# A change to a kernel

A Trainium2 kernel in Tile. Each change is traced through the code before it is run; then its result is given, and at the end why.

## The inputs

From the reference program:

~~~python
D_MODEL = 1024
BATCH = 1
SEQ = 128
DEPTH = 2
DEC_BATCH = 1
DEC_SEQ = 256
PAST_LEN = 128
GRID_W = 64
HEAD_DIM = 64
BRANCH_W = 512
N_BRANCH = 3
SSD_HEADS = 8
SSD_HEAD_DIM = 64
SSD_INNER = SSD_HEADS * SSD_HEAD_DIM
SSD_GROUPS = 2
SSD_STATE = 64
SSD_BC = SSD_GROUPS * SSD_STATE
SSD_CHUNK = 128
CONV_W = 5
CONV_CH = SSD_INNER + 2 * SSD_BC
NA_HEADS = 8
NA_ROWS = 8
NA_COLS = 16
NA_SLAB = 2 * NA_COLS
GQA_HEADS = 8
GQA_KV_HEADS = 2
ROPE_THETA = 10000.0
Q_BLOCK = 128
PEER_HEADS = 8
PEER_KEYS = 128
PEER_EXPERTS = PEER_KEYS * PEER_KEYS
PEER_QDIM = 256
PEER_TOPK = 16
PEER_TOK_BLOCK = 128
DN_ALPHA = (2 * DEPTH) ** 0.25
DN_BETA = (8 * DEPTH) ** -0.25
EPS = 1e-6
IN_SIZES = (SSD_INNER, SSD_INNER, SSD_BC, SSD_BC, 2 * SSD_HEADS,
            NA_HEADS * HEAD_DIM, NA_HEADS * HEAD_DIM, NA_HEADS * HEAD_DIM,
            GQA_HEADS * HEAD_DIM, GQA_KV_HEADS * HEAD_DIM, GQA_KV_HEADS * HEAD_DIM,
            N_BRANCH * D_MODEL)
IN_COLS = sum(IN_SIZES)
~~~

The reference program's inputs, by name, type and shape:

~~~text
x_prompt: float32 [1, 128, 1024]
x_sample: float32 [1, 256, 1024]
cache_na_k: float32 [1, 2, 128, 8, 64]
cache_na_v: float32 [1, 2, 128, 8, 64]
cache_gqa_k: float32 [1, 2, 128, 2, 64]
cache_gqa_v: float32 [1, 2, 128, 2, 64]
state_ssd: float32 [1, 2, 2, 8, 64, 64]
c: float32 [1, 1024]
c_ctx: float32 [1024]
w_mod: float32 [2, 1024, 6144]
b_mod: float32 [2, 6144]
w_in: float32 [2, 1024, 6672]
conv_w: float32 [2, 5, 768]
conv_b: float32 [2, 768]
ssd_a_log: float32 [2, 2, 8]
ssd_dt_bias: float32 [2, 2, 8]
ssd_d: float32 [2, 8]
ssd_norm_g: float32 [2, 512]
na_rpb: float32 [2, 8, 15, 31]
gqa_q_norm: float32 [2, 64]
gqa_k_norm: float32 [2, 64]
w_branch: float32 [2, 3, 512, 1024]
w_out: float32 [2, 1024, 1024]
ln1_g: float32 [2, 1024]
ln1_b: float32 [2, 1024]
ln2_g: float32 [2, 1024]
ln2_b: float32 [2, 1024]
peer_wq: float32 [2, 1024, 2048]
peer_keys: float32 [2, 8, 2, 128, 128]
peer_u: float32 [2, 16384, 1024]
peer_v: float32 [2, 16384, 1024]
~~~

## The kernel

This version passes the check below. Parts that the changes do not touch are left out, as marked.

~~~python
import math
from contextlib import ExitStack
import numpy as np
import concourse.bass as bass
import concourse.tile as tile
from concourse import mybir
from concourse._compat import with_exitstack
F32 = mybir.dt.float32
F32R = mybir.dt.float32r
F16 = mybir.dt.float16
I32 = mybir.dt.int32
U32 = mybir.dt.uint32
AF = mybir.ActivationFunctionType
ALU = mybir.AluOpType
AX = mybir.AxisListType
D = 1024
KD = 8
NP, NS, NTOK = 128, 256, 384
DEPTH = 2
IN_COLS = 6672
HD = 64
NEXP = 16384
TOPK = 16
EPS = 1e-6
ALPHA = (2 * DEPTH) ** 0.25
NEG = -1.0e30
RINT = 12582912.0
GSC = 4096.0
RAWC = 1024
N_RAW = 8
N_PROW = 5
LAG = 36
TB = 16
W_RATE = 2
N_PRE = (14, 18)
N_EXP = (10, 16)
P_TAIL = 5
N_FILL = (48, 32)
N_AFF = 640
P_AFF = 512
G_STT = 3
N_WQ = 2
N_U = 3
EQ_G = 0
N_OH = 1
N_GS = 0
U_R = {}
N_PSC = 8
CE_G = 0
S_NORM = 512
MOD_V = 1
N_FIRST = 3
P_END = 6
N_LAST = 2
C_ID = 0
C_TU = 128
C_TL = 256
C_MU = 384
C_ML = 512
C_CM = 640
C_IO = 704
C_COS = 832
C_SIN = 960
C_SEL = 1088
C_J = 1090
C_P = 1218
C_N = 1268
# ... lines 68 to 80 left out
    t[:, C_CM:C_CM + 64] = np.where((kc >= st) & (kc < st + 16), 0.0, NEG)
    t[:, C_IO:C_IO + 128] = i[None]
    inv = (1.0 / (np.float32(10000.0) ** (np.arange(0, 32, 2, dtype=np.float32) / np.float32(32)))).astype(np.float32)
    for qt in range(2):
        tok = qt * 128 + i
        for half, pos in ((0, tok // 64), (1, tok % 64)):
            ang = (pos.astype(np.float32)[:, None] * inv).astype(np.float64)
            co, si = np.cos(ang), np.sin(ang)
            b = qt * 64 + half * 32
            t[:, C_COS + b:C_COS + b + 16] = co
            t[:, C_COS + b + 16:C_COS + b + 32] = co
            t[:, C_SIN + b:C_SIN + b + 16] = -si
            t[:, C_SIN + b + 16:C_SIN + b + 32] = si
    t[:, C_SEL] = i % 32 == 0
    t[:, C_SEL + 1] = i % 32 == 1
    t[i, C_J + (i // 64) * 64 + 63 - c] = 1.0
    t[:, C_P:C_P + NCAND] = np.array(CPOS)
    return t
UNITS = [((0, 0, 0, 4), (0, 1, 0, 4)), ((0, 0, 4, 4), (0, 1, 4, 4))]
PARTS = [(0, 2), (0, 3), (0, 4), (1, 0), (1, 1), (0, 5), (1, 2), (1, 3), (1, 4), (1, 5)]
CAND = []
_o = 0
for _i in range(8):
    _n = 16 // (_i + 1)
    CAND.append((_i, _o, _n))
    _o += _n
NCAND = _o + 8
CLS, CEND, CPOS = [], [], []
for _q in range(4):
    _rows = {}
    for _a in range(16):
        _b0, _b1 = 4 * _q // (_a + 1), (4 * _q + 4) // (_a + 1)
        if _b1 > _b0:
            _rows[_a] = (_b0, _b1)
    _a = 0
    while _a < 16:
        if _a in _rows:
            _n = 1
            while _rows[_a][1] - _rows[_a][0] == 1 and _rows.get(_a + _n) == _rows[_a]:
                _n += 1
            _b0, _b1 = _rows[_a]
            CLS.append((_a, _n, _b0, _b1 - _b0))
            for _i in range(_n):
                for _j in range(_b0, _b1):
                    CPOS.append(CAND[_a + _i][1] + _j if _a + _i < 8 else NCAND - 16 + _a + _i)
            _a += _n
        else:
            _a += 1
    CEND.append(len(CPOS))
assert sorted(CPOS) == list(range(NCAND))
class PsumTags:
    def __init__(self, p, bufs):
        self.p, self.bufs = p, bufs
    def tile(self, shape, dt, name, tag):
        return self.p.tile(shape, dt, name=name, tag=tag, bufs=self.bufs[tag])
@with_exitstack
def hybrid_step(ctx: ExitStack, tc: tile.TileContext, A, O):
    nc = tc.nc
    V, S, T, G = nc.vector, nc.scalar, nc.tensor, nc.gpsimd
    dma = nc.sync.dma_start
    PSM = bass.MemoryType.PSUM
    def AP(src, off, dims):
        return bass.AP(tensor=src.tensor, offset=src.offset + off, ap=dims)
    uid = [0]
    def pool(stack, name, bufs=1, **kw):
        uid[0] += 1
        if "space" not in kw or kw["space"] == PSM:
            kw["reuse_waits"] = "tile"
        return stack.enter_context(tc.tile_pool(name=f"{name}{uid[0]}", bufs=bufs, **kw))
    def mk(p, shape, tag, dt=F32, bufs=None):
        uid[0] += 1
        kw = {} if bufs is None else {"bufs": bufs}
        return p.tile(shape, dt, name=f"{tag}_{uid[0]}", tag=tag, **kw)
    outer = pool(ctx, "outer")
    wst = pool(ctx, "wst", bufs=N_RAW)
    drm = pool(ctx, "drm", space=bass.MemoryType.DRAM)
    cst = mk(outer, [128, C_N], "cst")
    dma(out=cst, in_=A["const_table"])
    ident = cst[:, C_ID:C_ID + 128]
    triU = cst[:, C_TU:C_TU + 128]
    triL = cst[:, C_TL:C_TL + 128]
    maskU = cst[:, C_MU:C_MU + 128]
    maskL = cst[:, C_ML:C_ML + 128]
    colm = cst[:, C_CM:C_CM + 64]
    iota = cst[:, C_IO:C_IO + 128]
    flip = cst[:, C_J:C_J + 128]
    sel = cst[:, C_SEL:C_SEL + 2]
    cpos = cst[:, C_P:C_P + NCAND]
    ones = mk(outer, [128, 128], "ones")
    V.memset(ones, 1.0)
    eps = mk(outer, [128, 1], "eps")
    V.memset(eps, EPS)
    x = mk(outer, [128, 3, D], "x")
    dma(out=x[:, 0, :], in_=A["x_prompt"][0])
    dma(out=x[:, 1:3, :], in_=A["x_sample"][0].rearrange("(t p) d -> p t d", p=128))
    mcol = {(l, part): mk(outer, [128, KD, 2], f"mcol{l}{part}") for l in range(DEPTH) for part in range(6)}
    cond_rows, cond_drop = [None], [None]
    condT = mk(outer, [128, KD, 32], "condT")
    bmT = mk(outer, [128, DEPTH, 48], "bmT")
    def load_w(src, k=KD):
        t = mk(wst, [128, RAWC], "w")
        n = src.shape[-1]
        dma(out=t[:, :n], in_=src)
        return t[:, :n].rearrange("p (k n) -> p k n", k=k)
    def load_k(src):
        t = [load_w(src[j], 4) for j in range(2)]
        return [t[k // 4][:, k % 4, :] for k in range(KD)]
    def split(src, sp, kind, bufs, e=V):
        sh = list(src.shape)
        hi = mk(sp, sh, kind + "h", dt=F32R, bufs=bufs)
        S.copy(hi, src)
        lo = mk(sp, sh, kind + "l", dt=F32R, bufs=bufs)
        e.tensor_tensor(lo, src, hi.bitcast(F32), op=ALU.subtract)
        return hi, lo
    spool = [None]
    fill_n, first = [0], [0]
    def cond_prep(sp, ps1):
        cond = mk(sp, [128, 16], "cond")
        dma(out=cond, in_=A["cond"])
        dma(out=bmT, in_=A["b_mod"])
        V.memset(condT, 0.0)
        th = mk(sp, [128, 16], "cth")
        S.activation(th, cond, AF.Tanh, scale=0.5)
        cc = mk(sp, [128, 16], "cc")
        S.activation(cc, cond, AF.Copy, scale=0.5)
        V.scalar_tensor_tensor(condT[:, :, 0:2].rearrange("p k c -> p c k"), th.rearrange("p (c k) -> p c k", c=2), 1.0,
                               cc.rearrange("p (c k) -> p c k", c=2), op0=ALU.add, op1=ALU.mult)
        for part in (1, 4):
            b = bmT[:, :, part * KD:(part + 1) * KD]
            V.tensor_scalar(b, b, 1.0, None, op0=ALU.add)
    def adaln_unit(u, ps1, tags):
        ps = mk(ps1, [128, 512], tags[0])
        for k in range(KD):
            w = mk(wst, [128, RAWC], "w")
            dma(out=w, in_=A["w_mod"][u, k])
            for q in range(4):
                T.matmul(ps[32 * q:32 * q + 32, :256], condT[:, k, :], w[:, q * 256:(q + 1) * 256], start=(k == 0), stop=(k == KD - 1), tile_position=(0, 32 * q))
        mp = mk(outer, [128, 256], "modp")
        S.copy(mp, ps[:, :256])
        yield
        pt = mk(ps1, [128, 512], tags[1])
        for a in range(2):
            T.transpose(pt[:, a * 128:(a + 1) * 128], mp[:, a * 128:(a + 1) * 128], ident)
        pv = pt[:, :256].rearrange("p (a q m) -> p q a m", a=2, q=4)
        j = 0
        for l, part, k0, n in UNITS[u]:
            for c in range(2):
                V.tensor_tensor(mcol[l, part][:, k0:k0 + n, c].rearrange("p (q a) -> p q a", a=2), pv[:, j // 2:(j + n) // 2, :, c],
                                bmT[:, l, part * KD + k0:part * KD + k0 + n].rearrange("p (q a) -> p q a", a=2), op=ALU.add)
            j += n
    todo = [0, 1]
    begun = []
    def adaln(n, ps1, tags, flush=False):
        for _ in range(min(n, len(todo))):
            u = adaln_unit(todo.pop(0), ps1, tags)
            next(u)
            begun.append(u)
            if len(begun) > 1:
                next(begun.pop(0), None)
        while flush and begun:
            next(begun.pop(0), None)
    dots = [(l, part, k) for l, part in PARTS for k in range(KD)]
    def cond_begin(sp):
        cond_rows[0] = mk(sp, [128, 2, D], "condr")
        cond_drop[0] = mk(sp, [128, D], "condd", dt=F16)
        for c, name in enumerate(("c_ctx", "c")):
            r = cond_rows[0][:, c]
            dma(out=r, in_=AP(A[name], 0, [[0, 128], [1, D]]))
            S.activation(cond_drop[0], r, AF.Tanh, scale=0.5)
            V.scalar_tensor_tensor(r, cond_drop[0], 1.0, r, op0=ALU.add, op1=ALU.mult)
    def adaln_dots(n):
        for _ in range(min(n, len(dots))):
            l, part, k = dots.pop(0)
            w = mk(wst, [128, RAWC], "w")
            dma(out=w, in_=A["w_modT"][PARTS.index((l, part)), k])
            m = mcol[l, part]
            for c in range(2):
                V.scalar_tensor_tensor(cond_drop[0], w, 0.5, cond_rows[0][:, c], op0=ALU.mult, op1=ALU.mult, accum_out=m[:, k, c:c + 1])
            if k == KD - 1:
                V.tensor_tensor(m, m, bmT[:, l, part * KD:(part + 1) * KD][:, :, None].to_broadcast([128, KD, 2]), op=ALU.add)
    def mod_rows(l, part, j, dst, ps1, tag, scale=1.0):
        for hb in range(2):
            ps = mk(ps1, [128, 512], tag)
            for a in range(4):
                T.matmul(ps[:, a * 128:(a + 1) * 128], mcol[l, part][:, hb * 4 + a, j:j + 1].to_broadcast([128, 128]), ident,
                         start=True, stop=True)
            S.activation(dst[:, hb * 512:(hb + 1) * 512], ps, AF.Copy, scale=scale)
    def ln_scale(st, sp):
        mv = mk(sp, [128, 2], "bnmv", bufs=2)
        V.bn_aggr(mv, st)
        sd = mk(sp, [128, 1], "bnsd", bufs=2)
        S.activation(sd, mv[:, 1:2], AF.Sqrt, bias=eps)
        rs = mk(sp, [128, 1], "bnrs", bufs=2)
        V.reciprocal(rs, sd)
        nm = mk(sp, [128, 1], "bnnm", bufs=2)
        V.scalar_tensor_tensor(nm, mv[:, 0:1], -1.0, rs, op0=ALU.mult, op1=ALU.mult)
        return mv, rs, nm
    def normed(dst, src, st, sp, cols=512):
        mv, rs, nm = ln_scale(st, sp)
        if cols > 0:
            V.tensor_scalar(dst[:, 0:cols], src[:, 0:cols], mv[:, 0:1], rs, op0=ALU.subtract, op1=ALU.mult)
        S.activation(dst[:, cols:], src[:, cols:], AF.Identity, bias=nm, scale=rs)
    def ln_norm(t, sp, xt):
        st = mk(sp, [128, 4, 6], "bnst", bufs=2)
        for hb in range(2):
            V.bn_stats(st[:, hb, :], x[:, t, hb * 512:(hb + 1) * 512])
        normed(xt, x[:, t, :], st[:, 0:2], sp)
    def ln_mod_T(l, t, ish, isc, sp, xt, ps1, tag, raw, then=None):
        ln_norm(t, sp, xt)
        j = min(t, 1)
        for hb in range(2):
            ps = mk(ps1, [128, 512], tag)
            for q in range(4):
                k = hb * 4 + q
                T.transpose(ps[:, q * 128:(q + 1) * 128], xt[:, k * 128:(k + 1) * 128], ident)
            ks = slice(hb * 4, hb * 4 + 4)
            if hb == 0 or t < MOD_V:
                for q in range(4):
                    k = hb * 4 + q
                    S.activation(raw[:, k, :], ps[:, q * 128:(q + 1) * 128], AF.Identity, bias=mcol[l, ish][:, k, j:j + 1],
                                 scale=mcol[l, isc][:, k, j:j + 1])
            else:
                V.tensor_tensor(raw[:, ks, :], ps.rearrange("p (k t) -> p k t", k=4), mcol[l, isc][:, ks, j][:, :, None].to_broadcast([128, 4, 128]), op=ALU.mult)
                V.tensor_tensor(raw[:, ks, :], raw[:, ks, :], mcol[l, ish][:, ks, j][:, :, None].to_broadcast([128, 4, 128]), op=ALU.add)
            if then is not None:
                then(ks)
    def parts(h, hh, hl, e=V):
        S.copy(hh, h)
        e.tensor_tensor(hl, h, hh.bitcast(F32), op=ALU.subtract)
    def affine(t, r, lg, lb, cols):
        for e, c in ((V, slice(0, cols)), (G, slice(cols, D))):
            if c.start < c.stop:
                e.tensor_tensor(r[:, c], r[:, c], lg[:, c], op=ALU.mult)
                e.tensor_tensor(x[:, t, c], r[:, c], lb[:, c], op=ALU.add)
    def row_load(p, src, tag):
        r = mk(p, [128, D], tag)
        dma(out=r, in_=AP(src, 0, [[0, 128], [1, D]]))
        return r
    def proj3(wb, hh, hl, ps1, tag):
        m = wb.shape[2]
        first[0] -= 1
        wh, wl = split(wb, spool[0], "u", 2, G if first[0] >= 0 else V)
        ps = mk(ps1, [128, 512], tag)
        o = ps[:m, :NTOK]
        for k in range(KD):
            T.matmul(o, wh[:, k, :], hh[:, k, :], start=(k == 0), stop=False)
            T.matmul(o, wh[:, k, :], hl[:, k, :], start=False, stop=False)
            T.matmul(o, wl[:, k, :], hh[:, k, :], start=False, stop=(k == KD - 1))
        return o
    def blocks(src, b0, n):
        for j in range(n):
            yield load_w(src[b0 + j])
            if fill_n[0] > 0:
                fill_n[0] -= 1
                adaln_dots(1)
    def softplus(dst, src, sp):
        n = src.shape[1]
        a = mk(sp, [128, n], "sp_a")
        V.scalar_tensor_tensor(a, src, -1.0, src, op0=ALU.mult, op1=ALU.min)
        e = mk(sp, [128, n], "sp_e")
        S.activation(e, a, AF.Exp)
        u = mk(sp, [128, n], "sp_u")
        V.tensor_scalar(u, e, 1.0, None, op0=ALU.add)
        ln = mk(sp, [128, n], "sp_l")
        S.activation(ln, u, AF.Ln)
        r = mk(sp, [128, n], "sp_r")
        V.reciprocal(r, u)
        d = mk(sp, [128, n], "sp_d")
        V.scalar_tensor_tensor(d, u, -1.0, e, op0=ALU.add, op1=ALU.subtract)
        V.tensor_tensor(d, d, r, op=ALU.mult)
        V.tensor_tensor(ln, ln, d, op=ALU.subtract)
        V.scalar_tensor_tensor(dst, src, 0.0, ln, op0=ALU.max, op1=ALU.add)
    def softmax_T(sc, n, sp, ps1):
        mx = mk(sp, [128, 1], "mx", bufs=3)
        V.tensor_reduce(mx, sc, axis=AX.X, op=ALU.max, negate=True)
        p = mk(sp, [128, 384], "p", bufs=3)
        sm = mk(sp, [128, 1], "sm", bufs=3)
        S.activation(p[:, :n], sc, AF.Exp, bias=mx, accum_out=sm)
        r = mk(sp, [128, 1], "smr", bufs=3)
        V.reciprocal(r, sm)
# ... lines 361 to 367 left out
    def mixer(l, stack, right, ps1):
# ... lines 369 to 372 left out
        with ExitStack() as sc0:
# ... lines 374 to 378 left out
            if l == 0:
# ... lines 380 to 383 left out
                for k in range(KD):
# ... lines 385 to 389 left out
                    raw = mk(sp, [128, NTOK], "hraw", bufs=2)
                    for j, c in enumerate((slice(0, NP), slice(NP, NTOK))):
                        S.activation(raw[:, c], ps[:, c], AF.Identity, bias=mcol[l, 0][:, k, j:j + 1], scale=mcol[l, 1][:, k, j:j + 1])
                    parts(raw, hh[:, k, :], hl[:, k, :])
            for t in range(3 if l > 0 else 0):
                raw = mk(sp, [128, KD, 128], "hraw", bufs=2)
                ts = slice(t * 128, (t + 1) * 128)
                ln_mod_T(l, t, 0, 1, sp, mk(sp, [128, D], "xn", bufs=3), ps1, "pt", raw, lambda ks: parts(raw[:, ks], hh[:, ks, ts], hl[:, ks, ts], V if t == 2 else G))
        cond_begin(pool(stack, "cnd"))
        fill_n[0], first[0] = N_FILL[l], N_FIRST
        ysT = [mk(mo, [128, 4, NTOK], f"y{i}", dt=F32 if i else F32R) for i in range(3)]
        yl0 = mk(mo, [128, 4, NTOK], "ya", dt=F32R)
        nq = mk(mo, [128, 4, NTOK], "nq")
# ... lines 403 to 405 left out
        sp = pool(scope, "ssd")
# ... lines 407 to 433 left out
        PADW = 2 + NP + 4 + NS + 2
# ... lines 435 to 440 left out
        for c, wb in enumerate(blocks(wi, 4, 6)):
# ... lines 442 to 446 left out
            for j in range(1, 5):
                V.scalar_tensor_tensor(acc, xr[:, c, j:j + cw], prT[:, 6 * j + c:6 * j + c + 1], acc, op0=ALU.mult, op1=ALU.add)
            th = mk(sp, [128, cw], "cth", bufs=1)
            S.activation(th, acc, AF.Tanh)
            V.scalar_tensor_tensor(xc[:, c, 0:NP], th[:, 0:NP], 1.0, acc[:, 0:NP], op0=ALU.add, op1=ALU.mult)
            V.scalar_tensor_tensor(xc[:, c, NP:], th[:, NP + 4:], 1.0, acc[:, NP + 4:], op0=ALU.add, op1=ALU.mult)
        wdt = load_w(A["w_dt"][l])
        ps = proj3(wdt, hh, hl, ps1, "pp")
# ... lines 455 to 460 left out
        dtr = mk(sp, [128, 3, 16], "dtr")
        V.tensor_tensor(dtr, ps[:, :48].rearrange("p (t h) -> p t h", t=3), dtb[:, None, :].to_broadcast([128, 3, 16]), op=ALU.add)
        softplus(dt.rearrange("p t h -> p (t h)"), dtr.rearrange("p t h -> p (t h)"), sp)
        Am = mk(sp, [128, 16], "Am")
        S.activation(Am, alog, AF.Exp)
        a = mk(sp, [128, 3, 16], "a")
        V.scalar_tensor_tensor(a, dt, -1.0, Am[:, None, :].to_broadcast([128, 3, 16]), op0=ALU.mult, op1=ALU.mult)
        csn = mk(sp, [128, 3, 16], "csn")
        tot = mk(sp, [128, 3, 16], "tot")
# ... lines 470 to 478 left out
        V.tensor_tensor(wgt, tot, csn, op=ALU.add)
        S.activation(wgt, wgt, AF.Exp)
        V.tensor_tensor(wgt, wgt, dt, op=ALU.mult)
# ... lines 482 to 493 left out
        for t, d in ((1, 0), (2, 1), (0, 0), (0, 1)):
            xw = mk(sp, [128, 512], "xw")
            V.tensor_tensor(xw.rearrange("p (h q) -> p h q", h=8), xnat[:, t, :512].rearrange("p (h q) -> p h q", h=8),
                            wgt[:, t, d * 8:(d + 1) * 8][:, :, None].to_broadcast([128, 8, 64]), op=ALU.mult)
            ps = mk(ps1, [128, 512], "pa")
            if t == 0:
# ... lines 500 to 505 left out
                dma(out=O["new_state_ssd"][0, l, d].rearrange("(j h) p n -> (h p) j n", h=2), in_=so)
            else:
                T.matmul(ps, xnat[:, t, 512:640], xw, start=True, stop=True)
                for g in range(2):
                    gs = slice(g * 64, g * 64 + 64)
                    hv = h1T[gs, d].rearrange("p j (h q) -> p (j h) q", h=2)
                    V.tensor_tensor(hv, h0T[gs, d].rearrange("p j (h q) -> p (j h) q", h=2),
                                    etot[gs, t, d * 8 + g * 4:d * 8 + g * 4 + 4][:, :, None].to_broadcast([64, 4, 64]), op=ALU.mult)
                    V.tensor_tensor(hv, hv, ps[gs, g * 256:(g + 1) * 256].rearrange("p (h q) -> p h q", h=4), op=ALU.add)
        zT = mk(sp, [128, 4, NTOK], "zT")
        for j, wb in enumerate(blocks(wi, 0, 4)):
            ps = proj3(wb, hh, hl, ps1, "pp")
            zh = mk(sp, [128, NTOK], "zh", bufs=1)
            S.activation(zh, ps, AF.Tanh, scale=0.5)
            S.activation(zT[:, j, :], ps, AF.Copy, scale=0.5)
            V.scalar_tensor_tensor(zT[:, j, :], zh, 1.0, zT[:, j, :], op0=ALU.add, op1=ALU.mult)
        sq = mk(sp, [128, 4, NTOK], "xr")
        for t in range(3):
            cb = mk(sp, [128, 2, 128], "cb", bufs=2)
            for g in range(2):
                gs = slice(g * 64, g * 64 + 64)
                psc = mk(ps1, [128, 512], "pa")
                T.matmul(psc[:, :128], xc[gs, 4, t * 128:(t + 1) * 128], xc[gs, 5, t * 128:(t + 1) * 128], start=True, stop=True)
                S.copy(cb[:, g, :], psc[:, :128])
            ec = [mk(sp, [128, 4, 128], f"ec{d}") for d in range(2)] if t > 0 else None
            for g in range(2):
                gs = slice(g * 64, g * 64 + 64)
                E = []
                for d in range(2):
                    tri, msk = (triU, maskU) if d == 0 else (triL, maskL)
                    ps = mk(ps1, [128, 512], "pa")
                    for q in range(4):
                        h = d * 8 + g * 4 + q
                        T.matmul(ps[:, q * 128:(q + 1) * 128], a[:, t, h:h + 1].to_broadcast([128, 128]), tri, start=True, stop=True)
                    p4 = ps.rearrange("p (q l) -> p q l", q=4)
                    if t > 0:
                        S.activation(ec[d][gs], p4[gs], AF.Exp)
                        V.tensor_tensor(ec[d][gs], ec[d][gs], xc[gs, 5, t * 128:(t + 1) * 128][:, None, :].to_broadcast([64, 4, 128]), op=ALU.mult)
                    ex = mk(sp, [128, 4, 128], f"ex{d}")
                    V.tensor_tensor(ex, p4, msk[:, None, :].to_broadcast([128, 4, 128]), op=ALU.add)
                    for q in range(4):
                        h = d * 8 + g * 4 + q
                        S.activation(ex[:, q, :], ex[:, q, :], AF.Exp, bias=csn[:, t, h:h + 1])
                    E.append(ex)
                for j in (2 * g, 2 * g + 1):
                    py = mk(ps1, [128, 512], "pa")
                    for h2 in range(2):
# ... lines 553 to 560 left out
                        if t > 0:
                            jj = q // 2
                            sf = h0T if t == 1 else h1T
                            sb = h1T if t == 1 else h0T
                            T.matmul(o, sf[gs, 0, jj, h2 * 64:(h2 + 1) * 64], ec[0][gs, q, :], start=False, stop=False)
                            T.matmul(o, sb[gs, 1, jj, h2 * 64:(h2 + 1) * 64], ec[1][gs, q, :], start=False, stop=True)
# ... lines 567 to 574 left out
        rr = mk(sp, [128, 3], "rr")
        S.activation(rr, ps[:, 0:3], AF.Sqrt, bias=eps, scale=1.0 / 512)
        V.reciprocal(rr, rr)
        ps = mk(ps1, [128, 512], "pa")
        for t in range(3):
            T.matmul(ps[:, t * 128:(t + 1) * 128], rr[:, t:t + 1].to_broadcast([128, 128]), ident, start=True, stop=True)
        for j in range(4):
            y = mk(sp, [128, NTOK], "cacc", bufs=1)
# ... lines 583 to 585 left out
        for j, wb in enumerate(blocks(wi, 10, 4)):
            S.activation(nq[:, j, :], proj3(wb, hh, hl, ps1, "pp"), AF.Copy, scale=0.125)
        for j, wb in enumerate(blocks(wi, 14, 4)):
            S.copy(nk[:, j, :], proj3(wb, hh, hl, ps1, "pp"))
# ... lines 590 to 596 left out
        scope.close()
        mp = pool(right, "mrg", side="right")
        mg = mk(mp, [128, KD, NTOK], "mg")
        def branch(i):
            gb = blocks(wi, 28 + i * 8, 8)
            if i == 0:
                yh, yl = ysT[0], yl0
            else:
                yh = mk(mo, [128, 4, NTOK], ("nq", "nk")[i - 1], dt=F32R)
                yl = mk(mo, [128, 4, NTOK], ("ya", "nv")[i - 1], dt=F32R)
                S.copy(yh, ysT[i])
                V.tensor_tensor(yl, ysT[i], yh.bitcast(F32), op=ALU.subtract)
            for hb in range(4):
                wh, wl = split(load_w(A["w_branch"][l, i, hb], 4), spool[0], "u", 2)
                for jj in range(2):
                    dc = hb * 2 + jj
                    ps = proj3(next(gb), hh, hl, ps1, "pp")
                    sg = mk(sp, [128, NTOK], "sg", bufs=2)
                    S.activation(sg, ps, AF.Tanh, scale=0.5)
                    pb = mk(ps1, [128, 512], "pb")
                    js = slice(jj * 128, (jj + 1) * 128)
                    for k in range(4):
                        T.matmul(pb[:, :NTOK], wh[:, k, js], yh[:, k, :], start=(k == 0), stop=False)
                        T.matmul(pb[:, :NTOK], wh[:, k, js], yl[:, k, :], start=False, stop=False)
                        T.matmul(pb[:, :NTOK], wl[:, k, js], yh[:, k, :], start=False, stop=(k == 3))
                    if i == 0:
                        V.scalar_tensor_tensor(mg[:, dc, :], sg, 1.0, pb[:, :NTOK], op0=ALU.add, op1=ALU.mult)
                    else:
                        V.scalar_tensor_tensor(sg, sg, 1.0, pb[:, :NTOK], op0=ALU.add, op1=ALU.mult)
                        V.tensor_tensor(mg[:, dc, :], mg[:, dc, :], sg, op=ALU.add)
        sp = pool(scope, "att")
        gn = mk(sp, [128, 3, 768], "gn")
        gv4 = gn[:, :, :512].rearrange("p t (j v d) -> p t j v d", j=4, v=2)
        for j, wb in enumerate(blocks(wi, 22, 6)):
# ... lines 631 to 635 left out
            if j < 4:
                for t in range(3):
                    S.copy(gv4[:, t, 2 * (j % 2):2 * (j % 2) + 2, j // 2, :], ps[:, t * 128:(t + 1) * 128].rearrange("p (h d) -> p h d", h=2))
            else:
                S.copy(gn[:, :, j * 128:(j + 1) * 128], ps[:, :NTOK].rearrange("p (t c) -> p t c", t=3))
        dma(out=O["new_cache_na_v"][0, l].rearrange("s h d -> s (h d)"), in_=nv[:, 0, :])
# ... lines 642 to 657 left out
        for j in range(4):
            bias2 = []
            for h2 in range(2):
# ... lines 661 to 665 left out
                T.matmul(pb[:, :384], flip, bt.rearrange("p r c -> p (r c)"), start=True, stop=True)
                V.tensor_tensor(bt, pb[:, :384].rearrange("p (r c) -> p r c", r=6), colm[:, None, :].to_broadcast([128, 6, 64]), op=ALU.add)
                bias2.append(bt)
            for t in range(3):
                po = mk(ps1, [128, 512], "pa")
                for h2 in range(2):
                    h = 2 * j + h2
                    hs = slice(h2 * 64, h2 * 64 + 64)
                    ps = mk(ps1, [128, 512], "pa")
                    q = nq[hs, j, t * 128:(t + 1) * 128]
                    if t == 0:
                        T.matmul(ps[:, :128], q, nk[hs, j, 0:NP], start=True, stop=True)
                        pT = softmax_T(ps[:, :128], 128, sp, ps1)
                        vs = [nv[:, 0, :]]
                    else:
                        T.matmul(ps[:, 0:256], q, nk[hs, j, NP:NTOK], start=True, stop=True)
                        T.matmul(ps[:, 256:384], q, ckT[hs, j, :], start=True, stop=True)
# ... lines 683 to 707 left out
        for t in range(3):
# ... lines 709 to 712 left out
            V.tensor_reduce(ss, r1, axis=AX.X, op=ALU.add)
            S.activation(ss, ss, AF.Sqrt, bias=eps, scale=1.0 / 64)
            rs = mk(sp, [128, 10], "grs")
            V.reciprocal(rs, ss)
            V.tensor_tensor(qk, qk, rs[:, :, None].to_broadcast([128, 10, 64]), op=ALU.mult)
            V.tensor_tensor(qk[:, 0:8], qk[:, 0:8], qkg[:, 0:1, :].to_broadcast([128, 8, 64]), op=ALU.mult)
            V.tensor_tensor(qk[:, 8:10], qk[:, 8:10], qkg[:, 1:2, :].to_broadcast([128, 2, 64]), op=ALU.mult)
            if t == 0:
                dma(out=O["new_cache_gqa_k"][0, l].rearrange("s h d -> s (h d)"), in_=gn[:, 0, 512:640])
                src = qk
            else:
                co = cst[:, C_COS + (t - 1) * 64:C_COS + t * 64]
                si = cst[:, C_SIN + (t - 1) * 64:C_SIN + t * 64].rearrange("p (b z d) -> p b z d", b=2, z=2)
                r1 = mk(sp, [128, 10, 64], "r1")
                V.tensor_tensor(r1, qk, co[:, None, :].to_broadcast([128, 10, 64]), op=ALU.mult)
                r2 = mk(sp, [128, 10, 64], "r2")
                q5 = qk.rearrange("p h (b z d) -> p h b z d", b=2, z=2)
                r5 = r2.rearrange("p h (b z d) -> p h b z d", b=2, z=2)
                for b in range(2):
                    for z in range(2):
                        V.tensor_tensor(r5[:, :, b, z, :], q5[:, :, b, 1 - z, :], si[:, None, b, z, :].to_broadcast([128, 10, 16]), op=ALU.mult)
                V.tensor_tensor(r1, r1, r2, op=ALU.add)
                src = r1
            ps = mk(ps1, [128, 512], "pt")
            for j in range(4):
                T.transpose(ps[:, j * 128:(j + 1) * 128], src[:, 2 * j:2 * j + 2, :].rearrange("p h d -> p (h d)"), ident)
            S.activation(gqT[:, :, t * 128:(t + 1) * 128], ps.rearrange("p (j q) -> p j q", j=4), AF.Copy, scale=0.125)
            ps = mk(ps1, [128, 512], "pt")
            T.transpose(ps[:, :128], src[:, 8:10, :].rearrange("p h d -> p (h d)"), ident)
            V.tensor_copy(gkT[:, t * 128:(t + 1) * 128], ps[:, :128])
        for c in range(4):
            for t in range(3):
                po = mk(ps1, [128, 512], "pa")
                for h2 in range(2):
                    h = 2 * c + h2
                    kv, j = h // 4, h % 4
                    hs = slice(kv * 64, kv * 64 + 64)
                    ps = mk(ps1, [128, 512], "pa")
                    q = gqT[hs, j, t * 128:(t + 1) * 128]
                    if t == 0:
                        n = 128
                        T.matmul(ps[:, :128], q, gkT[hs, 0:NP], start=True, stop=True)
                        vs = [gn[:, 0, 640:768]]
                    else:
                        n = 384
                        T.matmul(ps[:, 0:256], q, gkT[hs, NP:NTOK], start=True, stop=True)
# ... lines 759 to 770 left out
    def mix_out(l, t, mg, w, grow, lg, lb, sp, ps1):
        res = mk(sp, [128, D], "res")
        st = mk(sp, [128, 4, 6], "bnst", bufs=2)
        for pc in range(4):
            ps = mk(ps1, [128, 512], "pp")
            for k in range(KD):
                T.matmul(ps[:, :256], mg[:, k, t * 128:(t + 1) * 128], w[pc][k], start=(k == 0), stop=(k == KD - 1))
            c = slice(pc * 256, (pc + 1) * 256)
            V.tensor_tensor(res[:, c], ps[:, :256], grow[min(t, 1)][:, c], op=ALU.mult)
            V.scalar_tensor_tensor(res[:, c], x[:, t, c], ALPHA, res[:, c], op0=ALU.mult, op1=ALU.add)
# ... lines 781 to 785 left out
    def top16(vals, idx, src, tmp):
        V.max(out=vals[:, 0:8], in_=src)
        V.max_index(out=idx[:, 0:8], in_max=vals[:, 0:8], in_values=src)
        V.match_replace(out=tmp, in_to_replace=vals[:, 0:8], in_values=src, imm_value=-3.0e38)
        V.max(out=vals[:, 8:16], in_=tmp)
        V.max_index(out=idx[:, 8:16], in_max=vals[:, 8:16], in_values=tmp)
    def routes(l, raws, hs, kT, rp, sp, ps1, later, res, half):
# ... lines 793 to 796 left out
        def pairs(t, h0):
            hs = slice(h0, h0 + 4)
            sf = mk(later[1], [128, 4, 2, 16], "sf")
            V.tensor_copy(sf, si[t].rearrange("p (h z) k -> p h z k", z=2)[:, hs])
# ... lines 801 to 803 left out
            for i, o, n in CAND:
                V.tensor_tensor(cand[:, :, o:o + n], s4[:, :, 0, i:i + 1].to_broadcast([128, 4, n]), s4[:, :, 1, 0:n], op=ALU.add)
            V.tensor_tensor(cand[:, :, NCAND - 8:], s4[:, :, 0, 8:16], s4[:, :, 1, 0:1].to_broadcast([128, 4, 8]), op=ALU.add)
            ce = mk(later[1], [128, 4, NCAND], "ce")
            o = 0
            for a0, na, b0, nb in CLS:
                n = na * nb
                u, w = sf[:, :, 0, a0:a0 + na], sf[:, :, 1, b0:b0 + nb]
                (G if CE_G else V).tensor_tensor(ce[:, :, o:o + n], u if na == n else u.to_broadcast([128, 4, n]), w if nb == n else w.to_broadcast([128, 4, n]), op=ALU.add)
                o += n
            ci = mk(later[1], [128, 4, 16], "cci", dt=U32)
# ... lines 815 to 818 left out
            for q, n in enumerate(CEND):
                oh = mk(later[1], [128, 4, 4, NCAND], "oh", bufs=N_OH)[:, :, :, :n]
                V.tensor_tensor(oh, cpos[:, None, None, :n].to_broadcast([128, 4, 4, n]), cf[:, :, 4 * q:4 * q + 4][:, :, :, None].to_broadcast([128, 4, 4, n]), op=ALU.is_equal)
                (G if EQ_G else V).tensor_tensor(oh, oh, ce[:, :, None, :n].to_broadcast([128, 4, 4, n]), op=ALU.mult)
                V.tensor_reduce(ef[t][:, hs, 4 * q:4 * q + 4], oh, axis=AX.X, op=ALU.add)
        def query(ps, wb, t):
            for k in range(KD):
                T.matmul(ps[:, t * 128:(t + 1) * 128], wb[:, k, :], raws[t][:, k, :], start=(k == 0), stop=(k == KD - 1))
# ... lines 827 to 859 left out
        for t in range(3):
            g = mk(rp, [128, 8, 16], f"gt{t}")
            V.tensor_tensor(g, cv[t], cv[t][:, :, 0:1].to_broadcast([128, 8, 16]), op=ALU.subtract)
            with tc.issue_after(later[3].ins):
                S.activation(g, g, AF.Exp)
            sm = mk(rp, [128, 8], "gsm")
            V.tensor_reduce(sm, g, axis=AX.X, op=ALU.add)
            V.reciprocal(sm, sm)
            V.tensor_tensor(g, g, sm[:, :, None].to_broadcast([128, 8, 16]), op=ALU.mult)
            res.append((ef[t].rearrange("p h k -> p (h k)"), g.rearrange("p h k -> p (h k)")))
        yield
    def gate_table(routes, rp, sp, ps1, gd, slot):
        i1T = mk(rp, [128, NS], "i1T", dt=F16)
        i2T = mk(rp, [128, NS], "i2T", dt=F16)
        ghT = mk(rp, [128, NS], "ghT", dt=F16)
        glT = mk(rp, [128, NS], "glT")
        iot = mk(rp, [128, 128, 2], "iot", dt=F16)
        V.tensor_copy(iot, iota[:, :, None].to_broadcast([128, 128, 2]))
        for t, (ef, g) in enumerate(routes):
            i1 = mk(sp, [128, 128], "i1")
# ... lines 880 to 886 left out
            T.transpose(ps[:, 256:384], g, ident)
            ts = slice(t * 128, (t + 1) * 128)
            S.copy(i1T[:, ts], ps[:, 0:128])
            S.copy(i2T[:, ts], ps[:, 128:256])
            S.activation(ghT[:, ts], ps[:, 256:384], AF.Copy, scale=GSC)
            V.scalar_tensor_tensor(glT[:, ts], ps[:, 256:384], GSC, ghT[:, ts], op0=ALU.mult, op1=ALU.subtract)
        made = []
        for b in range(NS // TB + 1):
            if b < NS // TB:
                ts = slice(b * TB, (b + 1) * TB)
                def bc(v):
                    return v[:, ts].rearrange("p (g z) -> p g z", z=2)[:, :, None, :].to_broadcast([128, TB // 2, 128, 2])
                i4 = iot[:, None].to_broadcast([128, TB // 2, 128, 2])
                oa = mk(sp, [128, TB // 2, 128, 2], "oa", dt=F16, bufs=2)
                V.tensor_tensor(oa, i4, bc(i1T), op=ALU.is_equal)
                ol = mk(sp, [128, TB // 2, 128, 2], "ol", dt=F16, bufs=2)
                V.tensor_tensor(ol, i4, bc(i2T), op=ALU.is_equal)
                oh = mk(sp, [128, TB // 2, 128, 2], "ohh", dt=F16, bufs=2)
                slot(V.tensor_tensor(oh, ol, bc(ghT), op=ALU.mult))
                for r in range(TB):
                    o = ol[:, r // 2, :, r % 2]
                    S.activation(o, o, AF.Copy, scale=glT[:, b * TB + r:b * TB + r + 1])
                made.append((b, oa, oh, ol))
            if b > 0:
                c, oa, oh, ol = made.pop(0)
                for q in range(TB // 4):
# ... lines 913 to 919 left out
                    if q % 2 == 0:
                        st = mk(wst, [128, RAWC], "w")
                    S.activation(st[:, (q % 2) * 512:(q % 2 + 1) * 512], ps, AF.Copy, scale=1.0 / GSC)
                    if q % 2:
                        t0 = c * TB + q * 4 - 4
                        dma(out=gd[t0:t0 + 8].rearrange("t a b -> a t b"), in_=st.rearrange("p (t e) -> p t e", t=8))
            yield
    def peer(l, mg, right, mps, ps1):
# ... lines 928 to 930 left out
        def prow():
            return mk(pp, [128, D], "prow", bufs=N_PROW)
# ... lines 933 to 951 left out
        def p_slots():
            hd = mk(dp, [128, 128], "hd")
            act = mk(dp, [128, 128], "pact")
            for j in range(128):
                row = prow()
                G.indirect_dma_start(out=row, out_offset=None, in_=utab, in_offset=bass.IndirectOffsetOnAxis(ap=ei[:, j:j + 1], axis=0))
                if j < N_GS:
                    G.tensor_tensor(row, row, tn, op=ALU.mult)
                    S.activation(row, row, AF.Copy, accum_out=hd[:, j:j + 1])
                else:
                    V.scalar_tensor_tensor(row, row, 1.0, tn, op0=ALU.mult, op1=ALU.mult, accum_out=hd[:, j:j + 1])
                yield
            S.activation(act, hd, AF.Gelu_apprx_tanh)
            V.tensor_tensor(act, act, gp, op=ALU.mult)
            for j in range(128):
                row = prow()
                G.indirect_dma_start(out=row, out_offset=None, in_=vtab, in_offset=bass.IndirectOffsetOnAxis(ap=ei[:, j:j + 1], axis=0))
                if j == 0:
                    acc = mk(dp, [128, D], "tn")
                    V.tensor_scalar(acc, row, act[:, 0:1], None, op0=ALU.mult)
                else:
                    V.scalar_tensor_tensor(acc, row, act[:, j:j + 1], acc, op0=ALU.mult, op1=ALU.add)
                yield
            st = mk(dp, [128, 4, 6], "bnst", bufs=2)
            for n, e in ((1, G), (0, V)):
                ns = slice(n * 512, (n + 1) * 512)
                e.tensor_tensor(acc[:, ns], acc[:, ns], end[0][:, 0, ns], op=ALU.mult)
                e.tensor_tensor(acc[:, ns], x[:, 0, ns], acc[:, ns], op=ALU.add)
# ... lines 980 to 984 left out
        def slots(n, after):
            with tc.issue_after(after.ins if hasattr(after, "ins") else after):
                while n_done[0] < n:
                    n_done[0] += 1
                    next(it, None)
        def half(z, ef):
            zs = slice(z * 64, z * 64 + 64)
            V.tensor_scalar(ei[:, zs], ef.rearrange("p h k -> p (h k)")[:, zs], float(l * NEXP), None, op0=ALU.add)
        finding = routes(l, raws, hs, kT, rp, pool(sc2, "rt"), ps1, later, rts, half)
        sp = pool(right, "fin", side="right")
        grow = [mk(sp, [128, D], f"grow{j}") for j in range(2)]
        for j in range(2):
            mod_rows(l, 2, j, grow[j], ps1, "pa", scale=0.5)
        lg, lb = row_load(sp, A["ln1_g"][l], "lg"), row_load(sp, A["ln1_b"][l], "lb")
        w = [load_k(A["w_out"][l, pc]) for pc in range(4)]
        for t in range(4):
# ... lines 1001 to 1004 left out
            if t > 0:
                ts = slice((t - 2) * 128, (t - 1) * 128)
                raw = prow().rearrange("p (k t) -> p k t", k=KD) if t == 1 else hs[:, :, ts]
                raws.append(raw)
                ln_mod_T(l, t - 1, 3, 4, dp, prow(), ps1, "pa", raw,
                         None if t == 1 else lambda ks: parts(raw[:, ks], hh[:, ks, ts], hl[:, ks, ts], V if t == 3 else G))
            if t == 1:
                for hb in range(2):
# ... lines 1013 to 1024 left out
        def table_rows(tab, c):
            t = mk(wst, [128, RAWC], "w")
            r0 = l * NEXP + c * 128
            dma(out=t, in_=tab[r0:r0 + 128, :])
            return t
        gel = {}
        utp = {}
        def u_load(c):
            t = mk(wst, [128, RAWC], "w")
            dma(out=t, in_=A["peer_uT"][l, c])
            if c < LAG - 1:
                utp[c] = (t.rearrange("p (k e) -> p k e", k=KD),)
                return
            uh = mk(spl, [128, KD, 128], "uh", dt=F32R, bufs=N_U)
            ul = mk(spl, [128, KD, 128], "ul", dt=F32R, bufs=N_U)
            t = t.rearrange("p (k e) -> p k e", k=KD)
            S.copy(uh, t)
            V.tensor_tensor(ul, t, uh.bitcast(F32), op=ALU.subtract)
            utp[c] = uh, ul
        def u_product(c):
            ut = utp.pop(c)
            ps = mk(pu, [128, 512], "hp")
            o = ps[:, :NS]
            for k in range(KD if len(ut) == 1 else 0):
                T.matmul(o, ut[0][:, k, :], hs[:, k, :], start=(k == 0), stop=(k == KD - 1))
            for k in range(KD if len(ut) == 2 else 0):
                uh, ul = ut
                T.matmul(o, uh[:, k, :], hh[:, k, :], start=(k == 0), stop=False)
# ... lines 1053 to 1058 left out
        def u_step(i):
            if i + 1 < LAG - 1:
                u_load(i + 1)
            u_product(i)
        n_u, last_gelu = [0], [None]
        def u_steps(n):
            while n_u[0] < n:
                u_step(n_u[0])
                n_u[0] += 1
        def tick(b):
            u_steps(U_R.get(b, 0))
# ... lines 1070 to 1106 left out
        def v_prepare(c):
            vop[c] = split(table_rows(vtab, c), gp_pool, "v", 2)
        def v_product(c, t, n=None):
            (vh, vl), (ah, al) = vop[c], aop[c]
            f, e = c == 0, c == 127
            ts = slice(t * 128, (t + 1) * 128)
            for n in (0, 1) if n is None else (n,):
                ns = slice(n * 512, (n + 1) * 512)
                o = out[t][n]
                T.matmul(o, ah[:, ts], vh[:, ns], start=f, stop=False)
                T.matmul(o, ah[:, ts], vl[:, ns], start=False, stop=False)
                T.matmul(o, al[:, ts], vh[:, ns], start=False, stop=e)
        for c in (0, 1):
            act_prepare(c)
        for i in range(LAG - 1, 128 + LAG):
# ... lines 1122 to 1133 left out
            if i == 127:
                for t in range(3):
                    S.activation(x[:, t, :], x[:, t, :], AF.Copy, scale=ALPHA)
                rows = mk(dp, [128, 2, D], "hh")
                for j in range(2):
# ... lines 1139 to 1148 left out
        for t in range(2):
# ... lines 1150 to 1154 left out
            for n in range(2):
                ns = slice(n * 512, (n + 1) * 512)
                V.tensor_tensor(r[:, ns], out[t][n], end[0][:, 1, ns], op=ALU.mult)
                (G if t + n < G_STT else V).tensor_tensor(r[:, ns], x[:, 1 + t, ns], r[:, ns], op=ALU.add)
                V.bn_stats(st[:, n, :], r[:, ns])
            normed(r, r, st[:, 0:2], dp, S_NORM)
            affine(1 + t, r, end[1], end[2], N_AFF)
        right.close()
        ph.close()
    for l in range(DEPTH):
        mps, left, right = ExitStack(), ExitStack(), ExitStack()
        ps1 = PsumTags(pool(mps, "mps", space=PSM), {"pp": 2, "pt": 2, "pa": 3, "pb": 1})
# ... lines 1167 to 1171 left out
_OUTS = (
# ... lines 1173 to 1177 left out
def blocked(inputs):
    d = {k: np.asarray(v) for k, v in inputs.items()}
    def cut(w, k, n):
        m = w.shape[:-2]
        w = w.reshape(*m, -1, k, 128, w.shape[-1] // n, n)
        i = len(m)
        w = w.transpose(*range(i), i + 3, i, i + 2, i + 1, i + 4)
        return w.reshape(*m, w.shape[i], w.shape[i + 1], 128, k * n)
# ... lines 1186 to 1189 left out
    d_mod = d["w_mod"]
    m = d_mod.reshape(DEPTH, KD, 128, 6, KD, 128)
    d["w_mod"] = np.stack([np.concatenate([m[l, :, :, part, k0:k0 + n].reshape(KD, 128, n * 128) for l, part, k0, n in u], axis=2) for u in UNITS])
    d["w_modT"] = np.stack([d_mod[l, :, part * D:(part + 1) * D].T.reshape(KD, 128, D) for l, part in PARTS])
    d["b_mod"] = d["b_mod"].reshape(DEPTH, 48, 128).transpose(2, 0, 1)
    d["cond"] = np.concatenate([d["c_ctx"].reshape(KD, 128), d["c"].reshape(KD, 128)]).T
    d["w_out"] = cut(d["w_out"], 4, 256)
    d["w_branch"] = cut(d["w_branch"], 4, 256)[:, :, :, 0]
    return d
def kernel(**inputs):
# ... lines 1200 to 1203 left out
    inputs = blocked(inputs)
    u_t = np.asarray(inputs["peer_u"]).reshape(DEPTH, 128, 128, KD, 128).transpose(0, 1, 4, 3, 2).reshape(DEPTH, 128, 128, D)
    for name, v in list(inputs.items()) + [("const_table", const_table()), ("peer_uT", u_t)]:
        v = np.ascontiguousarray(v)
        arrays[f"in_{name}"] = v
        a[name] = nc.dram_tensor(f"in_{name}", v.shape, mybir.dt.from_np(v.dtype), kind="ExternalInput").ap()
    for name, shape in _OUTS:
        o[name] = nc.dram_tensor(f"out_{name}", shape, F32, kind="ExternalOutput").ap()
# ... lines 1212 to 1216 left out
~~~

## The check

Each version is built for the chip and then run in the instruction-level simulator with its race detector on. The run must end, and the outputs must be finite and agree with the reference within bounds. A version can fail by a data race, a semaphore race, a deadlock, NaN or inf, wrong values, a read of memory that it has not written, or a refusal by the build. The simulator fills memory that was never written with NaN and refuses most reads of bytes that still belong to an earlier tile. Tile gives a tile its slot at its first write; tiles of one tag take their slots in the order in which the code first writes them, while other ready work may be reordered; a deadlock over slots is found when the kernel is built.

## Change 1, to the kernel above

~~~diff
--- before.py
+++ after.py
@@ -242,12 +242,13 @@
     dots = [(l, part, k) for l, part in PARTS for k in range(KD)]
     def cond_begin(sp):
         cond_rows[0] = mk(sp, [128, 2, D], "condr")
-        cond_drop[0] = mk(sp, [128, D], "condd", dt=F16)
+        cond_drop[0] = mk(sp, [128, 512], "condd")
         for c, name in enumerate(("c_ctx", "c")):
             r = cond_rows[0][:, c]
             dma(out=r, in_=AP(A[name], 0, [[0, 128], [1, D]]))
-            S.activation(cond_drop[0], r, AF.Tanh, scale=0.5)
-            V.scalar_tensor_tensor(r, cond_drop[0], 1.0, r, op0=ALU.add, op1=ALU.mult)
+            th = mk(wst, [128, RAWC], "w")
+            S.activation(th, r, AF.Tanh, scale=0.5)
+            V.scalar_tensor_tensor(r, th, 1.0, r, op0=ALU.add, op1=ALU.mult)
     def adaln_dots(n):
         for _ in range(min(n, len(dots))):
             l, part, k = dots.pop(0)
@@ -255,7 +256,7 @@
             dma(out=w, in_=A["w_modT"][PARTS.index((l, part)), k])
             m = mcol[l, part]
             for c in range(2):
-                V.scalar_tensor_tensor(cond_drop[0], w, 0.5, cond_rows[0][:, c], op0=ALU.mult, op1=ALU.mult, accum_out=m[:, k, c:c + 1])
+                V.scalar_tensor_tensor(w if c else cond_drop[0][:, None, :].to_broadcast([128, 2, 512]), w if c else w.rearrange("p (a b) -> p a b", a=2), 0.5, cond_rows[0][:, c] if c else cond_rows[0][:, c].rearrange("p (a b) -> p a b", a=2), op0=ALU.mult, op1=ALU.mult, accum_out=m[:, k, c:c + 1])
             if k == KD - 1:
                 V.tensor_tensor(m, m, bmT[:, l, part * KD:(part + 1) * KD][:, :, None].to_broadcast([128, KD, 2]), op=ALU.add)
     def mod_rows(l, part, j, dst, ps1, tag, scale=1.0):
~~~

### Trace

1. The diff, hunk by hunk.
- Hunk 1a: `cond_drop[0]` goes from `[128, D]` F16 to `[128, 512]` F32, tag `condd`, pool `cnd`.
- Hunk 1b: the Tanh of `r` goes into a new tile `th`, pool `wst`, tag `w`, `[128, RAWC]` F32; the following `scalar_tensor_tensor` reads `th`.
- Hunk 2: in `adaln_dots`, c=0 writes `cond_drop[0]` broadcast to `[128, 2, 512]` (step 0 on the middle dim), with `w` and `cond_rows[0][:, 0]` viewed as `[128, 2, 512]`. c=1 writes in place into `w`. Both keep `accum_out=m[:, k, c:c + 1]`.

2. Space. Old `condd`: 1024 × 2 = 2048 bytes per partition. New: 512 × 4 = 2048 bytes. `th` has the shape of every other `w` tile, 4096 bytes, so `wst` stays at 8 × 4096. No growth.

3. Does `th` fit? `r = cond_rows[0][:, c]` is `[128, 1024]` and RAWC = 1024. The Tanh on ScalarE writes all of `th` before `V.scalar_tensor_tensor(r, th, 1.0, r, ...)` reads it, and Tile orders that read. Both SBUF inputs start at partition 0. The value is r·(1 + tanh(r/2)), now with an fp32 tanh in place of an F16 one, so it is closer to the reference. The later factor 0.5 is unchanged.

4. Can the two extra `w` tiles per layer deadlock over the 8 slots? Take l=0. The `w` tiles in front of `cond_begin` belong to `adaln_unit` and are released by matmuls. `th` for c=0 needs the DMA into `r`, which needs only the `condr` slot. Its release needs one VectorE instruction that depends only on `th` and `r`. c=1 is the same. The next `w` tile, from `load_w` in `blocks`, is first written after the second `th`; its DMA waits on the sync queue behind the two `r` DMAs, which do not wait on it.

5. For l=1, an earlier `w` tile still held across `cond_begin` would matter. The printed holders are `load_k` (4 × 2 = 8 tiles, all slots, read by `mix_out` of layer 0), `u_load` and `table_rows`; their readers all lie inside `peer(0)` and none depends on `cond_rows` of layer 1. Parts of `mixer` and `peer` are left out, lines 369 to 389 among them; no cycle shows in the printed lines.

6. Is `cond_drop[0]` read unwritten? After the change `cond_begin` neither writes nor reads it. Its first access is the output of c=0 in `adaln_dots`, and no printed line reads it. The tile gets its slot at that write. Dots per layer: N_FILL = 48 then 32, total 80 = len(PARTS) × KD = 10 × 8, so both layers write it.

7. The in-place write for c=1. First dot (0,2,0): DMA fills `w`; c=0 reads `w` and writes `cond_drop`; c=1 reads `w` and overwrites it at the same offsets. The loop order puts the c=0 read first, and Tile tracks that write-after-read. Nothing reads `w` afterwards. Middle dot (1,0,0) and last dot (1,5,7) behave alike, each with a fresh `w`. Exact overlap of output and input is the form of `p_slots`, and each element is read before its own address is written. The accumulated sum is 0.5·w·r over 1024 elements, independent of what is stored.

8. The accumulator for c=0. The inputs walk (a, b) with steps 512 and 1, covering elements 0..1023 in order, so the sum runs over the same 1024 products. The Trainium skill, "ScalarE activation tables", speaks of the free dimension for ScalarE only; for VectorE over a 3-D pattern the Trainium skill does not say. `accum_out` is `[128, 1]`, one value per partition.

9. The broadcast output. The pattern is partition, [0, 2], [1, 512]: 1024 writes promised, 1024 results produced, which meets the exact count that the Trainium skill, "DVE: scalar operands, raw-bit mode, write accounting and state across instructions", demands. Addresses stay in 0..511, inside the tile. Each element is written twice by one instruction on one engine, and the bytes are never read. Is a zero step legal on a compute output? The Trainium skill, "DMA: Bandwidth & Descriptors", warns about repeated destination elements for DMAs only. For VectorE the Trainium skill does not say. Every other printed `to_broadcast` is on an input, so a builder refusal remains open and cannot be settled from the printed lines.

10. Neighbours on VectorE: consecutive c=0 writes to `cond_drop` and the final `tensor_tensor(m, m, ...)` at k=7 are tracked by Tile. The removed accesses take with them the waits on `cond_drop` inside `cond_begin`; `r` keeps its own chain of DMA, Tanh, update.

11. Weighing. No fault is certain. The riskiest new access is the step-0 output; its values are harmless because no line reads `cond_drop[0]` and the result leaves through `accum_out=m[:, k, c:c + 1]`. A build refusal of that operand ranks first among possible failures, a slot deadlock second. The forecast is a pass.

Verdict before the run: it passes the check (chance of passing: 66 in 100).

### Result

The version was refused by the build.

~~~text
AssertionError: TensorScalarPtr output 0 (condd_90_349): the access pattern [[512, 128], [0, 2], [1, 512]] ([step, count] pairs, steps in elements) names some elements more than once. No semaphore wait can go between two writes of one instruction, and bass does not define which of them stays (an accumulating DMA loses additions). Name each element once, or split the instruction into several, each waiting for the one before to complete.
  line 1168, in hybrid_step: mg = mixer(l, left, right, ps1)
  line 442, in mixer: for c, wb in enumerate(blocks(wi, 4, 6)):
  line 336, in blocks: adaln_dots(1)
  line 259, in adaln_dots: V.scalar_tensor_tensor(w if c else cond_drop[0][:, None, :].to_broadcast([128, 2, 512]), w if c else w.rearrange("p (a b) -> p a b", a=2), 0.5, cond_rows[0][:, c] if c else cond_rows[0][:, c].rearrange("p (a b) -> p a b", a=2), op0=ALU.mult, op1=ALU.mult, accum_out=m[:, k, c:c + 1])
~~~

## Trying a fix

The build rejects output 0, tile `condd`: in `[[512, 128], [0, 2], [1, 512]]`, 512 and 128 are the row length and partitions, `[0, 2]` is the step of `to_broadcast([128, 2, 512])`, and `[1, 512]` the columns. Hunk 2 thus sends 1024 results to 512 addresses, each named twice. Line 259 raises it at the first `adaln_dots(1)` from `blocks`. Step 9 left this refusal open. That the bytes are never read does not lift the rule. The repair has to name each element once per instruction: two 512-column halves do so in the F32 tile without enlarging it. Each half needs its own sum; `m[:, k, 1:2]` is free until c=1 writes it, so it can hold the second. The other printed `to_broadcast` calls are inputs.

~~~diff
--- before.py
+++ after.py
@@ -257,5 +257,8 @@
             m = mcol[l, part]
             for c in range(2):
-                V.scalar_tensor_tensor(w if c else cond_drop[0][:, None, :].to_broadcast([128, 2, 512]), w if c else w.rearrange("p (a b) -> p a b", a=2), 0.5, cond_rows[0][:, c] if c else cond_rows[0][:, c].rearrange("p (a b) -> p a b", a=2), op0=ALU.mult, op1=ALU.mult, accum_out=m[:, k, c:c + 1])
+                cs = slice(c * 512, (c + 1) * 512)
+                V.scalar_tensor_tensor(cond_drop[0], w[:, cs], 0.5, cond_rows[0][:, 0, cs], op0=ALU.mult, op1=ALU.mult, accum_out=m[:, k, c:c + 1])
+            V.tensor_tensor(m[:, k, 0:1], m[:, k, 0:1], m[:, k, 1:2], op=ALU.add)
+            V.scalar_tensor_tensor(w, w, 0.5, cond_rows[0][:, 1], op0=ALU.mult, op1=ALU.mult, accum_out=m[:, k, 1:2])
             if k == KD - 1:
                 V.tensor_tensor(m, m, bmT[:, l, part * KD:(part + 1) * KD][:, :, None].to_broadcast([128, KD, 2]), op=ALU.add)
~~~

Both halves now write 512 distinct elements, and their sums are added before the c=1 instruction overwrites the second column. Tile tracks those accesses, and `w` is overwritten only after both halves read it. No tile grows; each dot gains two VectorE instructions, 160 over 80 dots. The remaining risk is a second fault that the first refusal hid, such as a slot deadlock from `th` in `wst`; no cycle shows in the printed lines. Chance of passing: 87 in 100.

The patched version passed the check.

The run confirms that two 512-column writes and a joined sum pass the check; the patched version was not run on a chip. It cures the fault: each of the two half-row instructions names each element of its output once, and both halves reach the sum. It gives up the single c=0 instruction, and the c=1 dot now waits for the add to read `m[:, k, 1:2]`. The F32 scratch tile, `th` in `wst` and the in-place c=1 write remain. The printed code shows no other place to mend.

## Why change 1 failed

The deciding rule comes from the message: one instruction's output must name each element once, since no wait can go between two of its writes and bass does not define which stays. The assertion looks at the access pattern alone, not at later readers. Before the change these lines were protected by the `[128, D]` F16 tile, which had 1024 elements for 1024 writes.

On a chip. The build refuses this version, so no program exists and nothing reaches a chip.

The trace in hindsight. Step 9 reached the operand, worked out "[0, 2], [1, 512]" and "Each element is written twice", then left it: "a builder refusal remains open and cannot be settled from the printed lines". Step 11 ranked that refusal first yet forecast a pass, calling the output's values "harmless because no line reads `cond_drop[0]`". It let the unread output weigh toward a pass, and its "No fault is certain" was false; legality depends on the pattern, not on later readers.

Two signs were within reach in step 9: every other printed `to_broadcast` is on an input, and the DMA page of the Trainium skill that it cites gives as its reason that no semaphore wait can go between two writes of one DMA, a reason that carries over to any single instruction.

The counts hold: 2048 bytes both ways, 80 dots, 8 `load_k` tiles. Step 5's list of printed `w` holders is incomplete: it leaves out `st = mk(wst, [128, RAWC], "w")` in `gate_table`, which has no part in the refusal. The slot deadlock ranked second did not appear in the patched version, which keeps `th` in `wst`.

To carry over. When a change gives the output of an instruction a step-0 dimension with a count above 1, as `to_broadcast` does, or rows longer than the step between them, count writes against distinct elements. An output that names an element twice is refused by the build even when it is a scratch tile that nothing reads.
